# A change to a kernel

A Trainium2 kernel in raw Bass. Each change is traced through the code before it is run; then its result is given, and at the end why.

## The inputs

From the reference program:

~~~python
D_MODEL = 1024
BATCH = 1
SEQ = 256
DEPTH = 2
HEAD_DIM = 64
N_Q_HEADS = 8
N_KV_HEADS = 2
GQA_GROUP = N_Q_HEADS // N_KV_HEADS
ATTN_WIDTH = N_Q_HEADS * HEAD_DIM
KV_WIDTH = N_KV_HEADS * HEAD_DIM
N_CONV_GROUPS = 8
CONV_WIDTH = N_CONV_GROUPS * HEAD_DIM
MIX_WIDTH = ATTN_WIDTH + CONV_WIDTH
CONV_K = 3
WINDOW = 128
BLOCK = 128
D_FF = 2816
NORM_EPS = 1e-6
Q_END = ATTN_WIDTH
K_END = Q_END + KV_WIDTH
V_END = K_END + KV_WIDTH
CB_END = V_END + CONV_WIDTH
CC_END = CB_END + CONV_WIDTH
CH_END = CC_END + CONV_WIDTH
IN_WIDTH = CH_END
DEPTH_2 = 1
N_META = 16
GRID_W = 64
EPS = 1e-6
MLA_HEADS = 8
MLA_NOPE = 128
MLA_ROPE = 64
MLA_V = 128
MLA_Q_RANK = 256
MLA_KV_RANK = 256
MLA_WIDTH = MLA_HEADS * MLA_V
ROPE_BASE = 10000.0
Q_BLOCK = 128
NA_HEADS = 16
NA_HEAD_DIM = 64
NA_WIDTH = NA_HEADS * NA_HEAD_DIM
NA_WIN_R = 8
NA_WIN_C = 16
D_INNER = MLA_WIDTH + NA_WIDTH
IN_SIZES = (MLA_Q_RANK, MLA_KV_RANK, MLA_ROPE, MLA_WIDTH, NA_WIDTH, NA_WIDTH, NA_WIDTH, NA_WIDTH)
def setup_inputs(seed=0):
    out = dict(first_inputs(seed))
    for name, value in second_inputs(seed + 1).items():
        if name != "x":
            out[name + "_2"] = value
    return out
def setup_inputs(seed=0):
    import zlib
    import numpy as np
    out = dict(_drawn_inputs(seed))
    spreads = {}
    factors = {'attn_sink': 4.513,
     'norm_w_2': 6.012,
     'q_lat_norm_w_2': 8.0,
     'kv_lat_norm_w_2': 8.0,
     'mla_qn_w_2': 8.0,
     'mla_qpe_w_2': 8.0,
     'mla_kn_w_2': 8.0,
     'mla_kpe_w_2': 8.0,
     'na_q_norm_w_2': 8.0,
     'na_k_norm_w_2': 8.0,
     'na_meta_bias_2': 3.65}
    for name, (base, spread) in spreads.items():
        noise = np.random.default_rng([zlib.crc32(name.encode()), seed]).standard_normal(out[name].shape)
        drawn = base * np.exp(spread * noise) if base else spread * noise
        out[name] = jnp.asarray(drawn.astype(out[name].dtype))
    for name, factor in factors.items():
        out[name] = (out[name] * factor).astype(out[name].dtype)
    return out
~~~

## The kernel

This version passes the check below. Parts that the changes do not touch are left out, as marked.

~~~python
from contextlib import ExitStack
import numpy as np
import concourse.bass as bass
from concourse import mybir
F32 = mybir.dt.float32
F32R = mybir.dt.float32r
ACT = mybir.ActivationFunctionType
ALU = mybir.AluOpType
AX_X = mybir.AxisListType.X
P = 128
D = 1024
KT = D // P
T = 256
META = 16
TM = T + META
# ... lines 16 to 23 left out
MH, MN, MR = 8, 128, 64
NH = 16
GW, WR, WC = 64, 4, 16
QC, KC = 32, 40
HS = TM + 48
KW = KC * WR
NW = META + KW
# ... lines 31 to 33 left out
SLOTS = 4
PRIME = 1
LEAD = SLOTS - 1
# ... lines 37 to 42 left out
def slot_uses(pieces, start=0):
    return [len(range((s - start) % SLOTS, pieces, SLOTS)) for s in range(SLOTS)]
class Phase:
    def __init__(self, pieces, start, before, w8, cols):
        self.pieces, self.start, self.before, self.w8, self.cols = pieces, start, before, w8, cols
# ... lines 48 to 51 left out
def plan_layer():
    phases, before, w8 = {}, [0] * SLOTS, 0
    for name, pieces, start, cols in (
        ("gu1", GU, 0, PT8), ("dn1", DN, 0, PTD), ("qkv", QKV, 0, PT8), ("conv", CONV, 0, PT8),
        ("wout", WOUT, CONV % SLOTS, PT8), ("gu2", GU, 0, PT8), ("dn2", DN, 0, PTD),
    ):
        phases[name] = Phase(pieces, start, list(before), w8, cols)
        before = [b + u for b, u in zip(before, slot_uses(pieces, start))]
        if cols == PT8:
            w8 += pieces
    return phases, before
PHASES, LAYER_USES = plan_layer()
def tile_at(phase, i):
    return ASIDE.get((phase, i), 0)
# ... lines 66 to 70 left out
def mla_outputs():
    outs, piece = [], 0
    for kinds in ([("kv", 0)], [("kv", 1)], [("kpe", 0)], [("ql", 0)], [("ql", 1)], [("gate", 0)],
                  [("uv", t) for t in range(3)], [("kn", h) for h in range(4)], [("gate", 1)],
                  [("kn", h) for h in range(4, 8)], [("gate", 2)], [("uv", 3 + t) for t in range(3)],
                  [("qn", h) for h in range(4)], [("gate", 3)], [("qn", h) for h in range(4, 8)], [("gate", 4)],
                  [("qpe", j) for j in range(MH // 2)], [("gate", 5)], [("gate", 6)], [("gate", 7)]):
# ... lines 78 to 82 left out
    outs = [("naq", j, base + j) for j in range(8)]
# ... lines 84 to 91 left out
TOKENS = {"kv": TM, "kpe": TM, "ql": T, "kn": TM, "qn": T, "qpe": T, "naq": T, "nak": TM, "gate": T}
# ... lines 93 to 98 left out
def build(nc, xT, metaT, w8, wd, small, mats, btab, rope, colmask, metabias, relbias, out):
    with ExitStack() as ctx:
# ... lines 101 to 104 left out
        x = sb("x_res", [P, KT, TM])
# ... lines 106 to 111 left out
        sq = sb("squares", [P, 2, TM])
        h32 = sb("h_32", [P, 4, TM])
        sg = sb("silu_gate", [P, 2, T])
        g32 = sb("gated_32", [P, 2, T])
        lnv = sb("ln_mean", [P, 2, TM])
        acc = lnv[:, 1]
        rs = sb("rstd", [P, 2, TM])
        s_all = sb("scores_sb", [P, 4 * TM])
        pr_all = sb("probs", [P, 4 * TM])
        PT = sb("probs_T", [P, 4, 3 * BLK])
        S, Pr = (a[:, 0:6 * BLK].rearrange("p (s c) -> p s c", s=2) for a in (s_all, pr_all))
        S4, Pr4 = (a[:].rearrange("p (s c) -> p s c", s=4) for a in (s_all, pr_all))
        Sn = s_all[:, 0:4 * NW].rearrange("p (s c) -> p s c", s=4)
# ... lines 125 to 128 left out
        rop = sb("rope_sb", [P, 2, TM])
# ... lines 130 to 155 left out
        with ExitStack() as second:
# ... lines 157 to 160 left out
            kn = k_all[:, 0:8 * TM].rearrange("p (h c) -> p h c", h=8)
            kna = k_all[:].rearrange("p (h c) -> p h c", h=8)
            qn = sb("q_heads", [P, 8, T], F32, second)
            qp = sb("q_rope", [P, MH // 2, T], F32, second)
            V = sb("v_heads", [P, 3, D], F32, second)
            kp = sb("k_rope", [P, TM], F32, second)
            sgate = sb("silu_all", [P, 8, T], F32, second)
            rel_all = sb("rel_bias", [P, 4 * NW], F32, second)
# ... lines 169 to 172 left out
        xm = x[:, :, T:TM]
        msq, hm = (h32[:, i, 0:KT * META].rearrange("p (k c) -> p k c", k=KT) for i in (3, 2))
        hm_hi, hm_lo = (a[:].rearrange("p (k c) -> p k c", k=KT)[:, :, T:TM] for a in (hhi, hlo))
        QL0 = 2 * HS
        KEYS = (0, BLK, TM - BLK)
        latw = {"kv": (0, TM, HS), "ql": (QL0, T, T)}
        bank = [ctx.enter_context(nc.psum_tensor(f"bank{i}", [P, 512], F32)) for i in range(8)]
# ... lines 180 to 214 left out
        pj_done, pj_taken = sem("pj_done"), sem("pj_taken")
        rot_done, rt_done, rope_done = sem("rot_done"), sem("rt_done"), sem("rope_done")
# ... lines 217 to 219 left out
        silu_all = sem("silu_all_done")
        th_done = sem("th_done")
        fill_taken = sem("fill_taken")
        y_done, y_hi, y_lo = sem("y_done"), sem("y_hi_done"), sem("y_lo_done")
        res_done, stored = sem("res_done"), sem("stored")
        block = ctx.enter_context(nc.Block())
        def uses(phase, i, layer, lap=0):
            ph = PHASES[phase]
            return layer * LAYER_USES[ph.slot(i)] + lap + (ph.uses(i) + PRIME)
        def uses0(n):
            return n + PRIME
        def uses2(i):
            return LAYERS * LAYER_USES[i % SLOTS] + i // SLOTS + (1 + PRIME)
        def unit(v0, step, hh):
            return v0 + 2 * step + hh
        U0 = LAYERS * HEADS
        STEPS0 = LAYERS * QT
        def wait_output(eng, outs, n):
            piece = outs[n][2]
            if ends_piece(outs, n):
                eng.wait_ge(w_used[piece % SLOTS], uses2(piece))
            else:
                eng.wait_ge(pj_done, mid_outputs(outs, n))
        def fill_out(m):
            return bank[6 + m % 2][:, 0:T]
# ... lines 245 to 251 stand in the diff
            at = 0 if v % 4 < 2 else NK - NW - EDGE
            return Prn[:, v % 4, at:at + NW]
        def value_tiles(b):
            return ((0, EDGE, 0), (1, P, EDGE)) if b == 0 else ((1, P, 0), (2, EDGE, P))
        C_LOADS = 16 * 6
        @block.sync
        def _(sp):
            for s in raw_full:
                sp.sem_inc(s, 16 * PRIME)
            for p in range(2):
                half = slice(p * KT // 2, (p + 1) * KT // 2)
                sp.dma_start(x[:, half, 0:T], xT[:, half]).then_inc(x_loaded[p], 16)
            def load(src, cols, slot, count):
                sp.wait_ge(lo_ready[slot], count - 1)
                sp.dma_start(raw[:, slot, 0:cols], src).then_inc(raw_full[slot], 16)
            def load_phase(name, l, ffn=None):
                ph = PHASES[name]
                def piece(i, j):
                    src = w8[l * W8_LAYER + (ph.w8 + i) + j * SLOTS] if ffn is None else \
                        wd[l * (2 * DN) + (ffn * DN + i) + j * SLOTS]
                    load(src, ph.cols, ph.slot(i), uses(name, i, l, j))
                if name == "conv":
                    for i, (jj, kind) in enumerate(CONV_ORDER):
                        load(w8[l * W8_LAYER + (ph.w8 + 3 * jj + kind)], ph.cols, ph.slot(i), uses(name, i, l))
                    return
                with sp.Fori(0, ph.pieces // SLOTS) as j:
                    for r in range(SLOTS):
                        piece(r, j)
                for i in range(ph.pieces // SLOTS * SLOTS, ph.pieces):
# ... lines 281 to 297 left out
        def _(pool):
# ... lines 299 to 330 left out
            def meta_normed():
                pool.wait_ge(ms_done, 1)
                pool.tensor_tensor(hm, xm, rs[:, 0, T:TM].unsqueeze(1).broadcast_to([P, KT, META]), ALU.mult)\
# ... lines 334 to 345 left out
            pool.dma_start(x[:, :, T:TM], metaT).then_inc(c_loaded, 16)
# ... lines 347 to 376 left out
            pool.wait_ge(tr_done, U0 + 2 * MH)
            pool.memset(Prn[:, 0:2, NW:EDGE + P], 0.0)
            pool.memset(Prn[:, 2:4, 0:NK - NW - EDGE], 0.0)
# ... lines 380 to 388 left out
            for step in range(NH):
# ... lines 390 to 393 left out
                if step >= 2:
                    pool.wait_ge(nm_done, U0 + 2 * MH + 2 * (step - 1))
# ... lines 396 to 406 left out
        def _(act):
# ... lines 408 to 414 left out
            def split_ahead(name, nxt, l, i, j=0, last=True):
                ph, t = PHASES[name], i + LEAD
                if last and t >= ph.pieces:
                    n, t = PHASES[nxt], t - ph.pieces
# ... lines 419 to 483 left out
            def qkv(l):
                for i in range(LEAD):
                    split_ahead("qkv", "conv", l, i)
                for i in range(QKV - LEAD, QKV):
# ... lines 488 to 510 left out
            def conv(l):
                for i in range(CONV):
                    q, odd = divmod(i, 2)
                    if i == 2:
                        act.wait_ge(vt_done, l + 1)
                        act.activation(lnv[:, 0, T:TM], bank[OUT][:, T:TM], ACT.Ln, scale=1.0 / D, bias=EPS)\
# ... lines 517 to 520 left out
                        act.activation(rs[:, 0, T:TM], lnv[:, 0, T:TM], ACT.Exp, scale=-0.5).then_inc(ms_done, 1)
# ... lines 522 to 561 left out
                wout(l, l * 3 + 2)
                late_rstd(l * 3 + 2)
                gate_up("gu2", "dn2", l, 1)
                down("dn2", "gu1", l, l * 3 + 3)
            final_norm()
            def split2(piece):
                if piece < SECOND:
                    split(piece % SLOTS, PT8, uses2(piece))
            def gate_tanh(j, b):
                if 2 <= j < 8:
                    act.wait_ge(silu_all, j - 1)
                elif j >= 10:
                    act.wait_ge(fill_taken, j - 9)
                act.activation(sg[:, j % 2], b, ACT.Tanh, scale=0.5).then_inc(th_done, 1)
            def y_high(y):
                act.wait_ge(y_done, y + 1)
                act.activation(yhi[:, y * T:(y + 1) * T], g32[:, y % 2], ACT.Copy).then_inc(y_hi, 1)
            def nav_copy(outs, i):
                j = outs[i][1]
                if j >= 2:
                    act.wait_ge(nav_turned, j - 1)
                wait_output(act, outs, i)
                b, dst = bank[out_bank(outs, i)], PT[:, j % 2]
                act.activation(dst[:, META:META + T].rearrange("p (c r) -> p r c", r=WR),
                               b[:, 0:T].rearrange("p (r c) -> p r c", r=WR), ACT.Copy)
                act.activation(dst[:, 0:NK].rearrange("p (a m) -> p a m", m=META)[:, 0:NK // META:NK // META - 1],
# ... lines 588 to 594 stand in the diff
                        nav_copy(outs, n - LAG)
                    if n in st["normed"]:
                        m = st["normed"][n]
                        wait_output(act, outs, n)
                        if m >= 2:
                            act.wait_ge(sq_used[m % 2], m // 2)
                        square(m % 2, bank[n % 4][:, 0:TOKENS[outs[n][0]]])
                    g = st["done_at"].get(n - LAG - 1)
                    if g is not None and outs[st["groups"][g][0]][0] in latw:
                        for i in st["groups"][g]:
                            kind, k, _ = outs[i]
                            c = st["latent"][i]
                            act.wait_ge(pj_taken, st["n0"] + i + 1)
                            off, wid, step = latw[kind]
                            act.activation(yhi[:, off + k * step:off + k * step + wid], h32[:, c, 0:wid],
                                           ACT.Copy).then_inc(h_hi, 1)
                    i = n - LAG
                    g = st["done_at"].get(i)
                    if g is not None:
                        members = st["groups"][g]
                        kind = outs[members[0]][0]
                        m = st["normed"][members[-1]]
                        act.wait_ge(sq_used[m % 2], m // 2 + 1)
                        if g - st["g0"] >= 2:
                            act.wait_ge(pj_taken, st["n0"] + st["groups"][g - 2][-1] + 1)
                        rstd(bank[6 + g % 2][:, 0:TOKENS[kind]], g % 2, NORM_WIDTH[kind], TOKENS[kind], 8 + g + 1)
                    for piece in pieces[1:]:
                        split2(piece + LEAD)
            def probs_T(v0, step, cols):
                for hh in range(2):
                    v = unit(v0, step, hh)
                    act.wait_ge(tr_done, U0 + v + 1)
                    act.activation(PT[:, v % 4, 0:cols], bank[4 + hh][:, 0:cols], ACT.Copy).then_inc(pt_done, 1)
            def attention(v0, steps, mla):
                for i in range(steps + 3):
                    if not mla and 2 <= i < steps + 2:
                        probs_T(v0, i - 2, 2 * BLK)
                    if i < steps:
                        for hh in range(2):
                            v = unit(v0, i, hh)
                            act.wait_ge(nm_done, U0 + v + 1)
                            src = score_bank(i, hh, True) if mla else Sn[:, v % 4]
                            dst = Pr4[:, v % 4] if mla else probs_window(v)
                            act.activation(dst, src, ACT.Exp, bias=nm[:, v % 32:v % 32 + 1],
                                           scale=1.0 if mla else -1.0, accum_out=sums[:, v % 32:v % 32 + 1])\
# ... lines 640 to 645 stand in the diff
                        split2(FILL0 + i + LEAD)
                    if not mla and i < 8:
                        act.wait_ge(w_used[(FILL0 + i) % SLOTS], uses2(FILL0 + i))
                        gate_tanh(8 + i, fill_out(i))
                    p = (i - 3) // 2
                    if i >= 3 and i % 2:
                        for y in (2 * p, 2 * p + 1) if mla else (8 + p,):
                            y_high(y)
            projections(MLA, ST_MLA)
            act.preload_act_table_set("exp_and_others")
            attention(0, MH, True)
            act.preload_act_table_set("natural_log_exp_and_others")
            projections(NA, ST_NA)
            act.preload_act_table_set("exp_and_others")
            attention(2 * MH, NH, False)
            for piece in range(FILL0 + FILL, SECOND):
                split2(piece + LEAD)
        @block.vector
        def _(dve):
            for s in (*lo_ready, *gate_scaled, *up_scaled, *g_mul, *x_ready, cc_done, u_done, m_done):
                dve.sem_inc(s, PRIME)
            def split(slot, cols, count, at=0):
                dve.wait_ge(hi_ready[slot], count)
                dve.tensor_tensor(wlo[:, slot, at:at + cols], raw[:, slot, 0:cols],
                                  whi[:, slot, at:at + cols].bitcast(F32), ALU.subtract).then_inc(lo_ready[slot], 1)
            def split_ahead(name, nxt, l, i, j=0, last=True):
                ph, t = PHASES[name], i + LEAD
                if last and t >= ph.pieces:
                    n, t = PHASES[nxt], t - ph.pieces
# ... lines 675 to 746 left out
            def qkv(l):
# ... lines 748 to 750 left out
                for i in range(QKV):
# ... lines 752 to 757 left out
                    if i < LEAD:
# ... lines 759 to 878 left out
            dve.wait_ge(second_set, 1)
            def split2(piece):
                if piece < SECOND:
                    split(piece % SLOTS, PT8, uses2(piece))
            def normed_dst(kind, k, c):
                if kind in latw:
                    return h32[:, c, 0:TOKENS[kind]]
                if kind in ("kpe", "qpe"):
                    return S[:, c % 2, 0:TOKENS[kind]]
                return {"kn": kn, "qn": qn}[kind][:, k, :]
            def silu(count, j, gate, taken):
                dve.wait_ge(th_done, count + 1)
                dve.scalar_tensor_tensor(out=sgate[:, j], in0=sg[:, count % 2], scalar=1.0, in1=gate,
                                         op0=ALU.add, op1=ALU.mult).then_inc(taken, 1)
            def y_product(y, o):
                if y >= 2:
                    dve.wait_ge(y_lo, y - 1)
                dst, gate = g32[:, y % 2], sgate[:, y % 8]
                if y >= 8:
                    o = o.rearrange("p (c r) -> p r c", r=WR)
                    dst, gate = (a.rearrange("p (r c) -> p r c", r=WR) for a in (dst, gate))
                dve.scalar_tensor_tensor(out=dst, in0=o, scalar=0.5, in1=gate,
                                         op0=ALU.mult, op1=ALU.mult).then_inc(y_done, 1)
            def y_low(y):
                dve.wait_ge(y_hi, y + 1)
                dve.tensor_tensor(ylo[:, y * T:(y + 1) * T], g32[:, y % 2],
# ... lines 905 to 911 stand in the diff
                    if i in st["ropes"]:
                        c, nt = st["ropes"][i], TOKENS[outs[i][0]]
                        dst = kp[:] if outs[i][0] == "kpe" else qp[:, outs[i][1], :]
                        dve.wait_ge(rot_done, c + 1)
                        if c > 0:
                            dve.wait_ge(rope_done, c)
                        dve.tensor_tensor(Pr[:, 0, 0:nt], bank[SCORE][:, 0:nt], rop[:, 1, 0:nt], ALU.mult)
                        dve.tensor_tensor(Pr[:, 1, 0:nt], S[:, c % 2, 0:nt], rop[:, 0, 0:nt], ALU.mult)\
                           .then_inc(rt_done, 1)
                        dve.wait_ge(rt_done, c + 1)
                        dve.tensor_tensor(dst, Pr[:, 0, 0:nt], Pr[:, 1, 0:nt], ALU.add).then_inc(rope_done, 1)
                    g = st["done_at"].get(n - LAG - 1)
                    if g is not None and outs[st["groups"][g][0]][0] in latw:
                        for i in st["groups"][g]:
                            kind, k, _ = outs[i]
                            c = st["latent"][i]
                            off, wid, step = latw[kind]
                            dve.wait_ge(h_hi, 8 * KT + c + 1)
                            dve.tensor_tensor(ylo[:, off + k * step:off + k * step + wid], h32[:, c, 0:wid],
                                              yhi[:, off + k * step:off + k * step + wid].bitcast(F32), ALU.subtract)\
                               .then_inc(h_lo, 1)
                    g = st["done_at"].get(n - LAG)
                    if g is not None:
                        dve.wait_ge(rstd_done, 8 + g + 1)
                        for i in st["groups"][g]:
                            kind, k, _ = outs[i]
                            c = st["latent"].get(i, st["ropes"].get(i))
                            if i in st["ropes"] and c >= 2:
                                dve.wait_ge(rope_done, c - 1)
# ... lines 941 to 946 left out
                            elif kind == "nak":
                                meta_out = kna[:, k].rearrange("p (a m) -> p a m", m=META)
                                parts = [(kna[:, k, META:META + T].rearrange("p (c r) -> p r c", r=WR),
                                          *(a[:, 0:T].rearrange("p (r c) -> p r c", r=WR)
                                            for a in (bank[i % 4], rs[:, g % 2]))),
                                         (meta_out[:, 0:NK // META:NK // META - 1],
                                          *(a[:, T:TM].unsqueeze(1).broadcast_to([P, 2, META])
                                            for a in (bank[i % 4], rs[:, g % 2])))]
                            else:
                                parts = [(normed_dst(kind, k, c), bank[i % 4][:, 0:nt], rs[:, g % 2, 0:nt])]
                            for dst, src, rstd in parts:
                                ins = dve.scalar_tensor_tensor(
                                    out=dst, in0=src, scalar=sml[:, gain:gain + 1],
                                    in1=rstd, op0=ALU.mult, op1=ALU.mult)
                            ins.then_inc(pj_taken, 1)
                    i = n - LAG - 2
                    if 0 <= i < len(outs) and outs[i][0] == "nav":
                        j = outs[i][1]
                        dve.wait_ge(nav_turned, j + 1)
                        dve.tensor_copy(V[:, :, j * P:(j + 1) * P],
                                        bank[out_bank(outs, i)][:, 0:3 * P].rearrange("p (t c) -> p t c", t=3))\
                           .then_inc(pj_taken, 1)
                    i = n - LAG
                    if 0 <= i < len(outs):
                        kind, k, _ = outs[i]
                        if kind == "uv":
                            c, tt = divmod(k, 3)
                            wait_output(dve, outs, i)
                            v_out, v_in = V[:, tt, c * 512:(c + 1) * 512], bank[out_bank(outs, i)][:]
                            if tt < 2:
# ... lines 977 to 983 stand in the diff
                        split2(piece + LEAD)
                    if outs is MLA and 8 <= n < 8 + KT:
                        final_x(n - 8)
            def neg_max(v0, step, mla):
                for hh in range(2):
                    v = unit(v0, step, hh)
                    c, scores = v % 32, score_bank(step, hh, mla)
                    dve.wait_ge(sc_done, U0 + v + 1)
                    if mla:
                        dve.tensor_reduce(nm[:, c:c + 1], scores, AX_X, ALU.max, negate=True).then_inc(nm_done, 1)
                    else:
                        i = v - v0
                        dve.wait_ge(rel_ready, i + 1)
                        dve.tensor_tensor_reduce(Sn[:, v % 4], scores, rel[:, i % 4], -1.0, 3.0e38, ALU.add, ALU.min,
                                                 nm[:, c:c + 1]).then_inc(nm_done, 1)
            def normalise(v0, step, mla):
                v = unit(v0, step, 0)
                c = v % 32
                dve.wait_ge(exp_done, U0 + v + 2)
                dve.reciprocal(rec[:, c:c + 2], sums[:, c:c + 2]).then_inc(rec_done, 1)
                dve.wait_ge(rec_done, STEPS0 + v // 2 + 1)
                for hh in range(2):
                    pr = Pr4[:, (v + hh) % 4] if mla else probs_window(v + hh)
                    dve.tensor_scalar(pr, pr, rec[:, c + hh:c + hh + 1], None, ALU.mult).then_inc(pn_done, 1)
            def attention(v0, steps, mla):
# ... lines 1009 to 1018 stand in the diff
                    if not mla and 0 <= m < 8:
                        silu(8 + m, m, fill_out(m), fill_taken)
                    elif not mla and 8 <= m < FILL:
                        piece, o = FILL0 + m, m - 8
                        dve.wait_ge(w_used[piece % SLOTS], uses2(piece))
                        dve.tensor_tensor(x[:, o, 0:T], fill_out(m), x[:, o, 0:T], ALU.add).then_inc(fill_taken, 1)
                    if i >= 4 and i % 2 == 0:
                        p = (i - 4) // 2
                        for y in (2 * p, 2 * p + 1) if mla else (8 + p,):
                            y_low(y)
                    if i >= 3 and i % 2:
                        p = (i - 3) // 2
                        if mla:
                            dve.wait_ge(pv_done, U0 + unit(v0, i - 2, 1) + 1)
                            for hh in range(2):
                                y_product(2 * p + hh, bank[6 + p % 2][:, hh * T:(hh + 1) * T])
                        else:
                            dve.wait_ge(pv_done, U0 + unit(v0, i - 2, 1) + 1)
                            y_product(8 + p, bank[2 + p % 2][:, 0:T])
            projections(MLA, ST_MLA)
            attention(0, MH, True)
            projections(NA, ST_NA)
            attention(2 * MH, NH, False)
            for o in range(8):
                piece = FILL0 + FILL + o
                split2(piece + LEAD)
# ... lines 1045 to 1049 left out
        def _(pe):
# ... lines 1051 to 1166 left out
            def conv(l):
                pe.wait_ge(c_loaded, C_LOADS)
                scores_first(l, 0)
                for i in range(CONV):
# ... lines 1171 to 1183 left out
                    if i == 1:
                        pe.wait_ge(msq_step, 4)
                        pe.matmul(bank[OUT][:, T:TM], ones[:], msq[:, 0], start=True, stop=True)
# ... lines 1187 to 1209 left out
                for o in range(2, KT):
                    slot = PHASES["wout"].slot(o)
                    pe.wait_ge(lo_ready[slot], uses("wout", o, l))
                    pe.wait_ge(x_ready[o % 2], q * 4 + (o // 2 + PRIME - 4))
                    for k in range(KT):
                        mm = product(bank[2 + o % 2][:, 0:T], slot, k, ghi[:, k, :], glo[:, k, :], k == 0, k == KT - 1)
                    mm.then_inc(w_used[slot], 1)
            pe.wait_ge(const_set, 2)
            for l in range(LAYERS):
                gate_up("gu1", l, 0, l * 3)
                down("dn1", l, 0, l * 3 + 1)
                qkv(l, l * 3 + 1)
                conv(l)
                wout(l, l * 3 + 2)
                gate_up("gu2", l, 1, l * 3 + 2)
                down("dn2", l, 1, l * 3 + 3)
            final_sums()
            def begin(piece):
                pe.wait_ge(lo_ready[piece % SLOTS], uses2(piece))
            def turn_values(outs, i):
                j = outs[i][1]
                pe.wait_ge(nav_copied, j + 1)
                for n, at in enumerate((0, EDGE, EDGE + P)):
                    tr = pe.transpose(bank[out_bank(outs, i)][:, n * P:(n + 1) * P], PT[:, j % 2, at:at + P], ident)
                tr.then_inc(nav_turned, 1)
# ... lines 1235 to 1241 stand in the diff
                        begin(1)
                        for i in range(WARM):
                            pe.matmul(bank[2][:, 0:T], whi[:, 0, i % KT * P:(i % KT + 1) * P], ghi[:, i, :],
                                      start=True, stop=True)
                        pe.wait_ge(hm_lo_done, 1)
                        for i in range(KT):
                            pe.wait_ge(h_lo, 7 * KT + i + 1)
                            for a in range(2):
                                mm = product(bank[a][:, 0:TM], a, i, *hcols(i, TM), i == 0, i == KT - 1,
                                             at=tile_at("gu1", a))
                                if i == KT - 1:
                                    mm.then_inc(w_used[a], 1)
                    return
                if kind in ("kpe", "ql", "naq", "nak", "gate"):
                    begin(piece)
                    for i in range(KT):
                        mm = product(o[:, 0:TOKENS[kind]], slot, i, *hcols(i, TOKENS[kind]), i == 0, i == KT - 1,
                                     at=tile_at("gu1", 2) if piece == 2 else 0)
                elif kind in ("kn", "qn", "qpe"):
                    src, wid, step = latw["kv" if kind == "kn" else "ql"]
                    if k % 4 == 0:
                        begin(piece)
                    if k == 0:
                        pe.wait_ge(h_lo, 8 * KT + (2 if kind == "kn" else 4))
                    for i in range(2):
# ... lines 1267 to 1281 left out
                else:
                    f = k % 4
                    def values(kp_, ft):
                        s = (piece - 3 + kp_) % SLOTS
                        b = bank[out_bank(outs, n - f + ft)][:, 0:TM]
                        for i in range(2):
                            at = i * 512 + ft * P
                            wh, wl = whi[:, s, at:at + P], wlo[:, s, at:at + P]
                            xh, xl = hcols(2 * kp_ + i, TM)
                            pe.matmul(b, wh, xh, start=kp_ + i == 0, stop=False)
                            pe.matmul(b, wh, xl, start=False, stop=False)
                            mm = pe.matmul(b, wl, xh, start=False, stop=kp_ == 3 and i == 1)
                        return mm
                    if f == 0:
                        for kp_ in range(3):
                            begin(piece - 3 + kp_)
                            for ft in range(4):
                                if kp_ == 0 and k == 0 and ft == 3:
                                    pe.wait_ge(pj_taken, st_n0 + n - 2)
                                mm = values(kp_, ft)
                            mm.then_inc(w_used[(piece - 3 + kp_) % SLOTS], 1)
                        begin(piece)
                    mm = values(3, f)
                mm.then_inc(w_used[slot] if last else pj_done, 1)
            def sums_of(outs, st, n):
                g = st["done_at"].get(n)
                if g is not None:
                    kind = outs[st["groups"][g][0]][0]
                    lhs = ones64 if NORM_WIDTH[kind] == 64 else ones[:]
                    if g - st["g0"] >= 2:
                        pe.wait_ge(rstd_done, 8 + g - 1)
                    for a, i in enumerate(st["groups"][g]):
                        m = st["normed"][i]
                        sum_squares(m % 2, 28 + m // 2 + 1, a == 0, i == st["groups"][g][-1], TOKENS[kind],
# ... lines 1316 to 1322 stand in the diff
                    if outs is NA and 0 <= n - LAG - 1 < len(outs) and outs[n - LAG - 1][0] == "nav":
                        turn_values(outs, n - LAG - 1)
                    if outs is NA and n == LAG:
                        pe.wait_ge(y_done, 8)
                    sums_of(outs, st, n - LAG)
                    i = n - LAG - 1
                    if i in st["ropes"]:
                        c, nt = st["ropes"][i], TOKENS[outs[i][0]]
                        pe.wait_ge(pj_taken, st["n0"] + i + 1)
                        if c >= 1:
                            pe.wait_ge(rt_done, c)
                        pe.matmul(bank[SCORE][:, 0:nt], rot, S[:, c % 2, 0:nt], start=True, stop=True)\
# ... lines 1335 to 1340 stand in the diff
                        if step >= 2:
                            pe.wait_ge(exp_done, U0 + v - 3)
                        pe.matmul(o, qn[:, 2 * p + hh, tok], kn[:, 2 * p + hh, :], start=True, stop=False)
                    else:
                        if step >= 1:
                            pe.wait_ge(nm_done, U0 + v - 1)
                        r = slice(hh * HD, (hh + 1) * HD)
                        pe.matmul(o, qn[r, p, tok], kna[r, p, key_window(step % 2)], start=True, stop=True)\
                          .then_inc(sc_done, 1)
                for hh in range(2) if mla else ():
                    r, o = slice(hh * MR, (hh + 1) * MR), score_bank(step, hh, True)
                    pe.matmul(o, qp[r, p, tok], kp[r, :], start=False, stop=True).then_inc(sc_done, 1)
            def transposes(v0, step, mla):
                for hh in range(2):
                    v = unit(v0, step, hh)
                    pe.wait_ge(pn_done, U0 + v + 1)
                    if step >= 1:
                        pe.wait_ge(pt_done, U0 + v - 1 + PRIME)
                    for n, c in enumerate(KEYS if mla else (0, EDGE if step % 2 == 0 else P)):
                        src = Pr4[:, v % 4, c:c + BLK] if mla else Prn[:, v % 4, c:c + BLK]
                        tr = pe.transpose(bank[4 + hh][:, n * BLK:(n + 1) * BLK], src, ident)
                    tr.then_inc(tr_done, 1)
            def values_of(v0, step, mla):
                p, t = step // 2, step % 2
                if t == 0 and p >= 2:
                    pe.wait_ge(y_done, 2 * p - 2 if mla else 8 + p - 1)
                def value(n, hh):
                    v, h = unit(v0, step, hh), 2 * p + hh
# ... lines 1369 to 1377 left out
                    if last:
                        mm.then_inc(pv_done, 1)
                if mla:
                    for hh in range(2):
                        pe.wait_ge(pt_done, U0 + unit(v0, step, hh) + (1 + PRIME))
                        for n in range(3):
                            value(n, hh)
                else:
                    pe.wait_ge(pt_done, U0 + unit(v0, step, 1) + (1 + PRIME))
                    if step == 0:
                        pe.wait_ge(pj_taken, len(MLA) + len(NA))
                    for n in range(2):
                        for hh in range(2):
                            value(n, hh)
            def fill(m):
                piece = FILL0 + m
                begin(piece)
                if m >= 2:
                    pe.wait_ge(fill_taken, m - 1)
                else:
                    pe.wait_ge(pj_taken, len(MLA) + 23 + m)
                if m == 8:
                    pe.wait_ge(y_lo, 8)
                for k in range(KT):
                    xh, xl = hcols(k) if m < 8 else (yhi[:, k * T:(k + 1) * T], ylo[:, k * T:(k + 1) * T])
                    mm = product(fill_out(m), piece % SLOTS, k, xh, xl, k == 0, k == KT - 1)
# ... lines 1404 to 1416 stand in the diff
                    y = slice((y0 + k) * T, (y0 + k + 1) * T)
# ... lines 1418 to 1425 stand in the diff
            attention(2 * MH, NH, False)
            for piece in (FILL0 + FILL, FILL0 + FILL + 1):
                begin(piece)
            pe.wait_ge(fill_taken, FILL)
            for k in range(KT):
                pe.wait_ge(y_lo, 8 + k + 1)
                for o in range(2):
                    slot, y = (FILL0 + FILL + o) % SLOTS, slice((8 + k) * T, (9 + k) * T)
                    mm = product(bank[o][:, 0:T], slot, k, yhi[:, y], ylo[:, y], k == 0, k == KT - 1)
                    if k == KT - 1:
                        mm.then_inc(w_used[slot], 1)
            for o in range(2, 8):
                piece = FILL0 + FILL + o
                begin(piece)
                if o >= 4:
                    pe.wait_ge(res_done, o - 3)
                y_tiles(bank[o % 4][:, 0:T], piece % SLOTS, 8)
def out_bank(outs, n):
    return (4, 5, 0, 1, 2, 3, 6, 7)[outs[n][1]] if outs[n][0] == "nav" else n % 4
def ends_piece(outs, n):
    return n + 1 == len(outs) or outs[n + 1][2] != outs[n][2]
def mid_outputs(outs, n):
    before = 0 if outs is MLA else sum(not ends_piece(MLA, i) for i in range(len(MLA)))
    return before + sum(not ends_piece(outs, i) for i in range(n + 1))
def structure(outs, n0, g0, m0, base):
    st = {"n0": n0, "g0": g0, "groups": {}, "done_at": {}, "normed": {}, "latent": {}, "ropes": {}, "pieces": {}}
    g, seen = g0, base
    for n, (kind, k, piece) in enumerate(outs):
        st["pieces"][n] = list(range(seen, piece + 1)) if kind != "nav" else [piece - 3 + k % 4]
        seen = piece + 1
        if kind in NORM_WIDTH:
            st["normed"][n] = m0 + len(st["normed"])
            if kind in ("kv", "ql"):
                st["latent"][n] = len(st["latent"])
            if kind in ("kpe", "qpe"):
                st["ropes"][n] = len(st["ropes"])
            st["groups"].setdefault(g, []).append(n)
            if kind not in ("kv", "ql") or k == 1:
                st["done_at"][n] = g
# ... lines 1465 to 1470 stand in the diff
def tiles(w):
    k, n = w.shape
    return w.reshape(k // P, P, n // P, P).transpose(0, 2, 1, 3)
def by_output(w):
    t = tiles(w)
    kt, nt = t.shape[:2]
    t = t.transpose(1, 0, 2, 3).reshape(nt * (kt // 8), 8, P, P)
    return t.transpose(0, 2, 1, 3).reshape(-1, P, PT8)
def short_k(w):
    t = tiles(w).transpose(1, 0, 2, 3)
    return t.reshape(-1, 8, P, P).transpose(0, 2, 1, 3).reshape(-1, P, PT8)
def by_columns(w):
    k, n = w.shape
    t = w.reshape(k // (2 * P), 2, P, n // 512, 512).transpose(3, 0, 2, 1, 4)
    return t.reshape(-1, P, PT8)
def kernel(**inputs):
    import concourse.bacc as bacc
    from concourse.bass_utils import run_bass_kernel_spmd
    a = {k: np.asarray(v) for k, v in inputs.items()}
    heads = np.arange(HEADS).reshape(2, QT).T.reshape(-1)
    hcol = (heads[:, None] * HD + np.arange(HD)[None]).reshape(-1)
    pieces, downs = [], []
    for l in range(LAYERS):
        def ffn(name):
            g, up = by_output(a[name + "_wg"][l]), by_output(a[name + "_wu"][l])
            pieces.append(np.stack([g, up], 1).reshape(-1, P, PT8))
# ... lines 1497 to 1503 left out
        pieces.append(by_output(qkv))
        pieces.append(np.stack([by_output(cc), by_output(ch), by_output(cb)], 1).reshape(-1, P, PT8))
        wo = a["w_out"][l]
        pieces.append(by_output(np.concatenate([wo[0:attn][hcol], wo[attn:]], 0)))
# ... lines 1508 to 1511 left out
    ukv = a["w_ukv_2"][0].reshape(256, MH, 2, P)
    uq = a["w_uq_2"][0].reshape(256, MH, MN + MR)
    kinds = {"kv": by_output(kvlat), "kpe": by_output(np.concatenate([kpe, kpe], 1)), "ql": by_output(qlat),
             "kn": short_k(ukv[:, :, 0].reshape(256, -1)), "uv": by_columns(ukv[:, :, 1].reshape(256, -1)),
             "qn": short_k(uq[:, :, 0:MN].reshape(256, -1)), "qpe": short_k(uq[:, :, MN:].reshape(256, -1)),
             "gate": by_output(gmla)}
    taken = dict.fromkeys(kinds, 0)
    for n, (kind, _, _) in enumerate(MLA):
        if ends_piece(MLA, n):
            pieces.append(kinds[kind][taken[kind]:taken[kind] + 1])
            taken[kind] += 1
    wo2 = by_output(a["w_out_2"][0])
    pieces += [by_output(naq), by_output(nak), by_columns(nav), by_output(gna), wo2[0::2], wo2[1::2]]
    w8, wd = np.concatenate(pieces, 0), np.concatenate(downs, 0)
# ... lines 1526 to 1547 left out
    pos = np.concatenate([np.arange(META, TM), np.arange(META)]).astype(f)
# ... lines 1549 to 1573 left out
~~~

## The check

Each version is built for the chip and then run in the instruction-level simulator with its race detector on. The run must end, and the outputs must be finite and agree with the reference within bounds. A version can fail by a data race, a semaphore race, a deadlock, NaN or inf, wrong values, a read of memory that it has not written, or a refusal by the build. The simulator fills memory that was never written with NaN and refuses most reads of bytes that still belong to an earlier tile. The race detector takes semaphore waits and drains, with what follows from them, as order. Queue order serves between TensorE's matmuls and transposes, except in the row-tile case below; on another engine it does not order a compute instruction's write after an earlier compute instruction's read, whatever the distance. It also counts as data races, when nothing orders them, two engines on one PSUM bank and 32-partition quadrant, reads included; two matmuls from different row tiles of one tiling mode into one bank and quadrant; and two Pool instructions in which different Q7 cores both read or both write the same 16 partitions, the cores being counted from each operand's start partition. A wait on an engine's compute instruction covers its earlier compute instructions. Most reads of SBUF or PSUM bytes last written under another tensor's name are refused, padding included.

## Change 1, to the kernel above

~~~diff
--- before.py
+++ after.py
@@ -245,7 +245,7 @@
         def conv_bank(jj, kind):
             return bank[2 if (jj, kind) == (CT - 2, 2) else (2, 3, 0)[kind]][:, 0:T]
         def score_bank(step, hh, mla):
-            return bank[2 * (step % 2) + hh][:, 0:TM] if mla else bank[hh][:, 0:NW]
+            return bank[2 * ((step + 1) % 2) + hh][:, 0:TM] if mla else bank[hh][:, 0:NW]
         def key_window(b):
             return slice(0, NW) if b == 0 else slice(NK - NW, NK)
         def probs_window(v):
@@ -588,7 +588,7 @@
                                b[:, T:TM].unsqueeze(1).broadcast_to([P, 2, META]), ACT.Copy).then_inc(nav_copied, 1)
             def projections(outs, st):
                 for n in range(len(outs) + 4):
-                    pieces = st["pieces"].get(n, [])
+                    pieces = st["pieces"].get(n, []) if (outs, n) != (MLA, LAST_GATE) else []
                     for piece in pieces[0:1]:
                         split2(piece + LEAD)
                     if 0 <= n - LAG < len(outs) and outs[n - LAG][0] == "nav":
@@ -640,6 +640,8 @@
                                .then_inc(exp_done, 1)
                     if mla and i < steps:
                         gate_tanh(i, sgate[:, i])
+                    if mla and i == 1:
+                        split2(MLA[LAST_GATE][2] + LEAD)
                     if mla and 1 <= i <= steps:
                         probs_T(v0, i - 1, 3 * BLK)
                     if not mla and i < FILL:
@@ -905,7 +907,7 @@
                                   yhi[:, y * T:(y + 1) * T].bitcast(F32), ALU.subtract).then_inc(y_lo, 1)
             def projections(outs, st):
                 for n in range(len(outs) + LAG + 3):
-                    pieces = st["pieces"].get(n, [])
+                    pieces = st["pieces"].get(n, []) if (outs, n) != (MLA, LAST_GATE) else []
                     for piece in pieces[0:1]:
                         split2(piece + LEAD)
                     i = n - LAG - 2
@@ -977,7 +979,7 @@
                                 dve.tensor_copy(v_out, v_in).then_inc(pj_taken, 1)
                             else:
                                 dve.tensor_scalar(v_out, v_in, vmask[:], None, ALU.mult).then_inc(pj_taken, 1)
-                        if kind == "gate":
+                        if kind == "gate" and i != LAST_GATE:
                             wait_output(dve, outs, i)
                             dve.tensor_copy(sgate[:, k], bank[i % 4][:, 0:T]).then_inc(pj_taken, 1)
                     for piece in pieces[1:]:
@@ -1009,10 +1011,15 @@
                 for i in range(steps + 3):
                     if 1 <= i <= steps:
                         normalise(v0, i - 1, mla)
+                    if mla and i == 1:
+                        wait_output(dve, MLA, LAST_GATE)
+                        dve.tensor_copy(sgate[:, MLA[LAST_GATE][1]], bank[0][:, 0:T]).then_inc(pj_taken, 1)
                     if i < steps:
                         neg_max(v0, i, mla)
                     if mla and i < steps:
                         silu(i, i, sgate[:, i], silu_all)
+                    if mla and i == 1:
+                        split2(MLA[LAST_GATE][2] + LEAD)
                     if not mla and 1 <= i <= FILL:
                         split2(FILL0 + i - 1 + LEAD)
                     m = i - 1
@@ -1235,7 +1242,7 @@
             def run(outs, n, st_n0):
                 kind, k, piece = outs[n]
                 slot, last = piece % SLOTS, ends_piece(outs, n)
-                o = bank[n % 4]
+                o = bank[n % 4] if outs is NA or n != LAST_GATE else bank[0]
                 if kind == "kv":
                     if k == 0:
                         begin(0)
@@ -1316,7 +1323,7 @@
                                     6 + g % 2, lhs)
             def projections(outs, st):
                 for n in range(len(outs) + LAG + 2):
-                    if n < len(outs):
+                    if n < len(outs) and (outs is NA or n != LAST_GATE):
                         if n >= 4:
                             pe.wait_ge(pj_taken, st["n0"] + min(n - 3, 16 if outs is NA else n))
                         run(outs, n, st["n0"])
@@ -1335,6 +1342,10 @@
                           .then_inc(rot_done, 1)
             def scores(v0, step, mla):
                 p, tok = step // 2, slice(step % 2 * P, (step % 2 + 1) * P)
+                if mla:
+                    pe.wait_ge(rope_done, 2 + p)
+                    if step < 2:
+                        pe.wait_ge(pj_taken, len(MLA) if step else QPE_LAST + 1)
                 for hh in range(2):
                     v, o = unit(v0, step, hh), score_bank(step, hh, mla)
                     if mla:
@@ -1404,13 +1415,17 @@
                 mm.then_inc(w_used[piece % SLOTS], 1)
             def attention(v0, steps, mla):
                 for i in range(steps + 2):
+                    if mla and i == 1:
+                        pe.wait_ge(pj_taken, LAST_GATE - 1)
+                        run(MLA, LAST_GATE, 0)
+                        transposes(v0, 0, mla)
                     if i < steps:
                         scores(v0, i, mla)
                         if not mla:
                             fill(i)
                     if i >= 2:
                         values_of(v0, i - 2, mla)
-                    if 1 <= i <= steps:
+                    if (2 if mla else 1) <= i <= steps:
                         transposes(v0, i - 1, mla)
             def y_tiles(o, slot, y0):
                 for k in range(KT):
@@ -1418,8 +1433,6 @@
                     mm = product(o, slot, k, yhi[:, y], ylo[:, y], k == 0, k == KT - 1)
                 mm.then_inc(w_used[slot], 1)
             projections(MLA, ST_MLA)
-            pe.wait_ge(rope_done, 1 + MH // 2)
-            pe.wait_ge(pj_taken, len(MLA))
             attention(0, MH, True)
             projections(NA, ST_NA)
             pe.wait_ge(pj_taken, len(MLA) + 20)
@@ -1465,6 +1478,8 @@
                 g += 1
     return st
 MLA, NA = mla_outputs(), na_outputs()
+LAST_GATE = len(MLA) - 1
+QPE_LAST = LAST_GATE - 3
 ST_MLA = structure(MLA, 0, 0, 0, 0)
 ST_NA = structure(NA, len(MLA), len(ST_MLA["groups"]), len(ST_MLA["normed"]), MLA_PIECES)
 MLA_SCALE = float(np.float32((MN + MR) ** -0.5))
~~~

### Trace

1. Hunks in order.
 - `score_bank`: MLA parity flips. Even steps use banks 2, 3 and odd steps use banks 0, 1.
 - ACT `projections`: empty piece list at `(MLA, LAST_GATE)`.
 - ACT `attention`: `split2(MLA[LAST_GATE][2] + LEAD)` at i = 1.
 - DVE `projections`: the same empty piece list, and no gate copy at `LAST_GATE`.
 - DVE `attention`, i = 1: a wait and a copy bank 0 -> `sgate`, incrementing `pj_taken`; later the split.
 - PE `run`: the last gate goes to bank 0 instead of `n % 4`.
 - PE `projections`: skips it.
 - PE `scores`: new waits on `rope_done` and `pj_taken`.
 - PE `attention`, i = 1: wait, gate, `transposes(v0, 0)`; the tail transposes start at i = 2.
 - PE main: two waits removed before MLA attention.
 - Module: `LAST_GATE`, `QPE_LAST`.

2. Indices from `mla_outputs`: kv 0-1, kpe 2, ql 3-4, gate0 5, uv 6-8, kn 9-12, gate1 13, kn 14-17, gate2 18, uv 19-21, qn 22-25, gate3 26, qn 27-30, gate4 31, qpe 32-35, gate5 36, gate6 37, gate7 38. The length is 39, so `LAST_GATE` = 38 and `QPE_LAST` = 35, which is indeed qpe3. Both names are module globals that `build` reads only when it runs, after their definition.

3. What does a `pj_taken` value mean? Only DVE increments it. Groups and gates are both handled at `n - LAG`, so late outputs count in index order. A value of 36 means outputs 0..35 are consumed, 37 adds gate5, 38 adds gate6, and the moved copy makes 39. NA therefore starts from the same base of 39 as `st["n0"]`.

4. Is the bank for step 0 free? Banks 2 and 3 last held outputs 34 and 35 (34 % 4 = 2, 35 % 4 = 3); output 38 no longer visits bank 2. `pe.wait_ge(pj_taken, len(MLA) if step else QPE_LAST + 1)` gives 36, so DVE has scaled both. DVE scaled only after `rstd_done`, and ACT's squares of those banks precede its rstd. ACT reads are covered too. DVE may still be copying gates 5 and 6, but those sit in banks 0 and 1.

5. Are the operands of step 0 ready? All kn and qn lie below index 36. `rope_done >= 2 + p`: kpe is c = 0 and qpe0 is c = 1, so 2 means both are written. For p = 1 the value is 3 (qpe1), and for p = 3 it is 5, equal to the removed `1 + MH // 2`. Each step reads just `qp[r, p, tok]` and `kp`.

6. The removed rope wait also protected the rotation bank and `Pr`. Can the attention overwrite them under ropes still running? ACT's first exp into `Pr4` waits `nm_done`, incremented by DVE in `attention`, after every rope instruction of DVE's `projections`. A wait on that instruction covers the earlier ones. PE's first transpose into banks 4 and 5 waits `pn_done`, later still on DVE. The value of `SCORE` is left out, but projections cycle banks 0-3 and sums take 6-7. Even in bank 4 or 5 its reads are ordered by `pn_done`.

7. PE at i = 1: `pe.wait_ge(pj_taken, LAST_GATE - 1)` is 37, so gate5, the previous tenant of bank 0 (36 % 4 = 0), is out. `run` takes the gate branch and `begin(piece)` wants `lo_ready` for the last piece. Pieces of outputs 36, 37, 38 are consecutive, so that split was issued at n = 36 through `piece + LEAD`, before attention on both ACT and DVE. `hcols` data serve NA gates and projections later, so they still hold. The branch does not use `st_n0`, passed as 0. `mm.then_inc(w_used[slot])` fires because `ends_piece` is true at the final output.

8. Is there a cycle at i = 1? DVE first does `normalise(0)`, needing `exp_done` of step 0, which ACT gives at i = 0. Then `wait_output(dve, MLA, LAST_GATE)` waits `w_used`; PE gives that after step 0 and the gate, without needing anything newer from DVE than count 37. DVE copies and posts 39. PE meanwhile runs `transposes(v0, 0)` on `pn_done`, already posted, and then `scores(1)` on 39. DVE's `neg_max(1)` follows. ACT's exp of step 1 follows that, then `gate_tanh(1)`, which has no wait, then the split. DVE's `silu(1)` gets `th_done` 2, and DVE's split gets `hi_ready`. ACT's `probs_T(0)` finds `tr_done`. No loop closes.

9. The deferred split: piece + 3 reuses the slot of piece - 1, that is gate6's weights, whose run ended inside PE's projections. ACT's split body is left out, but its call order is unchanged: NA at n = 0 continues with `MLA_PIECES + LEAD`, one further. SP's loads wait on `lo_ready` in order and are only delayed. Tuple inequality with NA is true at any n, so NA pieces are untouched.

10. Bank 0 between engines: gate write, DVE read under `w_used`, then `scores(1)` under 39. Bank 1: gate6 is count 38, also under 39. Step 2 returns to banks 2, 3: v = 4 gives `exp_done >= U0 + 1` and v = 5 gives `U0 + 2`, exactly step 0's heads. A middle trip, step 5, uses banks 0, 1: v = 10 waits U0 + 7, unit 6 of step 3, the same bank. Parity is shifted, but the distance of two steps holds.

11. The end of attention: step 7 now sits in banks 0, 1, and NA output 0 writes bank 0 with no wait for n < 4. Is that open? PE's last trip i = 9 runs `values_of(7)`, waiting `pt_done` for unit 15. That copy follows the transpose, which follows `pn_done`, the exp and `neg_max`. All readers of banks 0-3 have finished.

12. Transposes by hand: i = 1 gives step 0, i = 2 gives step 1 after `values_of(0)`, and i = 8 gives step 7. Each step occurs once, and the `pt_done` thresholds keep their sequence. `values_of(0)` at i = 2 writes bank 6; `pt_done` comes from ACT after its last rstd read of banks 6, 7.

13. `sgate[:, 7]`: written by DVE at i = 1. The first reader is ACT's `gate_tanh(7)`, which waits `silu_all >= 6`, posted by DVE's silu at i = 5, so the copy is covered. DVE's own in-place silu at i = 7 waits `th_done` 8, which follows that ACT read. The operands are legal: VectorE reads fp32 PSUM and writes SBUF.

14. Row tiles: heads' 64-row matmuls go to different banks. The gate and NA writes into bank 0 meet them across DVE and ACT waits, not queue order alone.

15. Nothing found stays open. The riskiest new access is the last gate in bank 0, between gate5's copy and step 1's scores; it is closed by `pj_taken` 37 before it and `len(MLA)` after it. The forecast is a pass, with a small remainder for the left-out split body and Pool lines.

Verdict before the run: it passes the check (chance of passing: 92 in 100).

### Result

The version passed the check. It also gave the right result on a Trainium2 chip.

## Why change 1 passed

A near version failed with a data race:

~~~text
PsumBankConflict: PSUM bank conflict (core 0): PE WRITE(bank0) and the earlier DVE READ(bank0) both use PSUM bank 0, partitions 0-31, and nothing orders them: the earlier instruction is DVE instruction #1092 and engine PE is only synchronized with DVE instructions through #1090.
Prior Instruction I-4086 : DVE TensorCopy wait:S[w_used1]>=80 out=[dt.float32@silu_all_set+1280:[[2048, 128], [1, 256]]] in=[dt.float32@bank0_set:[[512, 128], [1, 256]]]  update:S[pj_taken]++1
[cut]
~~~

From that version to this one:

~~~diff
--- before.py
+++ after.py
@@ -1417,4 +1417,5 @@
                 for i in range(steps + 2):
                     if mla and i == 1:
+                        pe.wait_ge(pj_taken, LAST_GATE - 1)
                         run(MLA, LAST_GATE, 0)
                         transposes(v0, 0, mla)
~~~

The weakest spot is bank 0 when PE runs the postponed last gate. Output 36 (gate5) also used bank 0, since 36 % 4 = 0, and DVE copies it out late. `pe.wait_ge(pj_taken, LAST_GATE - 1)` waits for 38 - 1 = 37, so outputs 0 to 36 are taken before `run(MLA, LAST_GATE, 0)` writes.

The near version differs by that one line. Its scores for step 0 wait only for `QPE_LAST + 1` = 36, which ends at output 35. The message names the reader: a DVE TensorCopy from bank 0 into `silu_all_set+1280`. 1280 / 256 = 5, so it is gate5's copy, #1092, while PE is synchronized only through #1090. The PE writer is not named; it is likely the first matmul of the last gate.

The deciding rule, two engines on one bank and quadrant needing order, is in the check's text and the message. The Trainium skill's PSUM page agrees: such a collision raises a hardware error and can give wrong data. The near version on a chip: not run. After the copy, `len(MLA)` = 39 holds step 1's scores back from bank 0.

The trace in hindsight. The forecast was right. Step 7 decided it: count 37 puts gate5's copy before the bank 0 write, exactly the pair the near version left open.

Step 7 also has one false statement: the last piece's split "was issued at n = 36 through `piece + LEAD`". With LEAD = 3, the piece three before it belongs to qpe, whose first output is 32, so the split was issued at n = 32; n = 36 issues the following piece. Its conclusion, a split before attention, stands.

Step 9 leans on ACT's left-out `split` body and step 6 on the unprinted value of `SCORE`. The pass settles both doubts for the checker's run.

To carry over. When an output is moved later and given another PSUM bank, find that bank's previous tenant and check that the writer waits for a count that includes its last reader on the other engine.
